# A change to a kernel

A Trainium2 kernel in raw Bass. Each change is traced through the code before it is run; then its result is given, and at the end why.

## The inputs

From the reference program:

~~~python
D_MODEL = 1024
BATCH = 1
SEQ = 512
DEPTH = 2
GRID_W = 64
CTX_LEN = 256
HEAD_DIM = 64
BRANCH_W = 256
N_BRANCH = 4
A_Q_HEADS = 4
A_KV_HEADS = 2
D_Q_HEADS = 4
D_KV_HEADS = 2
FNET_GROUPS = 4
SGU_GROUPS = 4
GROUP_W = 64
CHUNK = 128
Q_BLOCK = 128
WINDOW = 128
ROPE_BASE = 10000.0
EPS = 1e-6
KV_W = 128
IN_SIZES = (BRANCH_W, KV_W, KV_W, BRANCH_W,
            BRANCH_W, KV_W, KV_W, BRANCH_W,
            BRANCH_W, BRANCH_W,
            BRANCH_W, BRANCH_W, BRANCH_W)
IN_W = 9 * BRANCH_W + 4 * KV_W
CHUNK_2 = 64
ROPE_THETA = 10000.0
NORM_EPS = 1e-6
F32 = jnp.float32
SSM_HEAD_DIM = 64
SSM_HEADS = D_MODEL // SSM_HEAD_DIM
SSM_INNER = SSM_HEADS * SSM_HEAD_DIM
SSM_STATE = 128
SSM_GROUPS = 2
CONV_WIDTH = 4
SSM_CONV_CH = SSM_INNER + 2 * SSM_GROUPS * SSM_STATE
DIFF_HEAD_DIM = 64
DIFF_HEADS = D_MODEL // (2 * DIFF_HEAD_DIM)
DIFF_WIDTH = DIFF_HEADS * 2 * DIFF_HEAD_DIM
EVEN_SIZES = (SSM_INNER, SSM_CONV_CH, SSM_HEADS, DIFF_WIDTH, DIFF_WIDTH, DIFF_WIDTH)
def setup_inputs(seed=0):
    out = dict(first_inputs(seed))
    for name, value in second_inputs(seed + 1).items():
        if name != "x":
            out[name + "_2"] = value
    return out
def setup_inputs(seed=0):
    import zlib
    import numpy as np
    out = dict(_drawn_inputs(seed))
    spreads = {}
    factors = {'ctx': 3.239,
     'norm_w': 6.703,
     'qn_a': 8.0,
     'kn_a': 8.0,
     'qn_d': 8.0,
     'kn_d': 8.0,
     'sink_d': 8.0,
     'b_sp': 8.0,
     'b_merge': 8.0,
     'norm_mix_2': 20.873,
     'ev_conv_b_2': 58.688,
     'ev_d_skip_2': 200.0,
     'ev_gate_norm_2': 64.0,
     'ev_subln_2': 64.0,
     'od_lam_re_2': 64.0,
     'od_lam_im_2': 37.272,
     'od_log_step_2': 42.32,
     'od_b_re_2': 54.544,
     'od_b_im_2': 54.12,
     'od_c_re_2': 53.008,
     'od_c_im_2': 54.224,
     'od_d_skip_2': 64.0,
     'od_b_glu_2': 200.0,
     'od_q_norm_2': 200.0,
     'od_kv_norm_2': 200.0,
     'norm_ffn_2': 34.674,
     'norm_final_2': 186.497,
     'ev_lambdas_2': 3.704}
    for name, (base, spread) in spreads.items():
        noise = np.random.default_rng([zlib.crc32(name.encode()), seed]).standard_normal(out[name].shape)
        drawn = base * np.exp(spread * noise) if base else spread * noise
        out[name] = jnp.asarray(drawn.astype(out[name].dtype))
    for name, factor in factors.items():
        out[name] = (out[name] * factor).astype(out[name].dtype)
    return out
~~~

## The kernel

This version passes the check below. Parts that the changes do not touch are left out, as marked.

~~~python
import concourse.bass as bass
from concourse import mybir
from contextlib import ExitStack
import numpy as np
F32 = mybir.dt.float32
I32 = mybir.dt.int32
F32R = mybir.dt.float32r
ACT = mybir.ActivationFunctionType
ALU = mybir.AluOpType
AX = mybir.AxisListType
P = 128
D = 1024
KD = D // P
SEQ = 512
CTX = 256
TOK = SEQ + CTX
# ... lines 17 to 19 left out
PANEL = 256
EPS = 1e-6
NEG = -3.0e38
BANK = 512
ARENA = 53120
FFN = 2816
KF = FFN // P
HALVES = (12, 10)
SSM_HEADS = 16
NCH = SEQ // P
S5G = 32
S5J = 8
S5K = SEQ // S5J
# ... lines 33 to 42 left out
        self.at, self.n = {}, 0
# ... lines 44 to 54 left out
PACK2 = Pack([("ones", 128), ("ident", 128), ("norm_mix", 16), ("norm_ffn", 16), ("norm_final", 8),
# ... lines 56 to 61 left out
def win_jobs(l):
    tiles = TILES if l == 0 else XT_TILES
    jobs = []
    for panel, kind in enumerate(WIN_KINDS):
        if kind in ("q", "z", "u"):
            jobs += [(panel, kind, m, "dve" if kind == "q" else "act") for m in range(2)]
        elif kind == "kv":
            jobs += [(panel, "k", 0, "dve")]
            jobs += [(panel, "vt", t, "dve") for t in range(TILES)]
        else:
            jobs += [(panel, kind, t, "dve" if kind == "f" else "act") for t in range(tiles)]
    return jobs
# ... lines 74 to 80 stand in the diff
    jobs = win_jobs(0)
    p = jobs[n][0]
    odd = [j for j in range(1, len(jobs), 2) if jobs[j][0] == p]
# ... lines 84 to 99 left out
PANEL0, JOB0, DONE, SPLITS, IS_SPLIT = {}, {}, [], [], []
# ... lines 101 to 129 left out
def build(nc, xt, ctxt, cvec, pack1, pack_c, w_fnet, w_ada, w_in, w_br, w_merge, w_out,
          pos, pack2, s5_bc, ev_w_in, ev_w_out, od_w_in, w_glu, w_uq, w_ukv, od_w_out, ffn_gate, ffn_up, ffn_down, out):
    ctx = ExitStack()
    with ctx:
        def sem(name):
            return ctx.enter_context(nc.semaphore(name))
        psum = ctx.enter_context(nc.psum_tensor("psum", [P, 8 * BANK], F32))
# ... lines 137 to 150 left out
        def take(*shape, at=None):
            if at is None:
                at = where[0]
                where[0] += -(-int(np.prod(shape)) // 16) * 16
            return place(at, shape, F32)
        def parts(*shape, at):
            return [place(start, shape, F32R) for start in at]
        xT = take(KD, TOK)
# ... lines 159 to 197 left out
        ada_first = [take(KD, PANEL, at=h_at + n * 2048) for n in range(6)] + [take(KD, PANEL, at=gate_at + n * 2048) for n in range(2)]
        sq1, rs1, ts1 = take(2, TOK, at=mrg_at), take(TOK, at=mrg_at + 2 * TOK), take(2, TOK, at=mrg_at + 3 * TOK)
# ... lines 200 to 205 left out
        pk2_at = (ARENA - PACK2.n) // 16 * 16
        pk2 = take(PACK2.n, at=pk2_at)
        def c2(name, *shape):
            a, n = PACK2.at[name]
            ap = pk2[:, a:a + n]
            if len(shape) > 1:
                names = "abcd"[:len(shape)]
                ap = ap.rearrange(f"p ({' '.join(names)}) -> p {' '.join(names)}",
                                  **{x: s for x, s in zip(names[1:], shape[1:])})
            return ap
# ... lines 216 to 218 left out
        A = h_at + 2 * KD * SEQ
        S = A + 16384
        sq2, rs2, ts2 = take(2, SEQ, at=S), take(SEQ, at=S + 1024), take(2, SEQ, at=S + 1536)
# ... lines 222 to 247 left out
        hid_parts = parts(HALVES[0], SEQ, at=(A, A + HALVES[0] * SEQ))
# ... lines 249 to 251 left out
        cq = take(3, SEQ, at=A + 2048)
        ckv = take(2, SEQ, at=A + 3584)
        sbc = take(4, S5G, 16, at=A + 4608)
# ... lines 255 to 260 stand in the diff
        yg = take(4, SEQ, at=A + 15616)
        yc = take(4, SEQ, at=A + 17664)
        qm, km = take(MLAH, SEQ, at=A + 6656), take(MLAH, SEQ, at=A + 10752)
        Tm = take(S5J, S5G, 16, at=h_at)
        ublk = take(S5G, S5K, at=h_at + 4096)
# ... lines 266 to 269 left out
        ysb = take(S5J, S5G, 16, at=w_at)
        sq3, rs3 = take(2, SEQ, at=w_at), take(SEQ, at=w_at + 1024)
        pr_mla = (take(2, 2, SEQ, at=w_at), take(2, SEQ, at=w_at + 2048))
        powers = take(4, S5J, S5G, at=w_at + 4096)
        tw = take(2, S5G, 16, at=w_at + 5120)
        r8 = take(S5G, S5K, at=w_at + 4096)
# ... lines 276 to 282 stand in the diff
        ident2, ones2 = c2("ident"), c2("ones")
# ... lines 284 to 290 stand in the diff
        gemm_done = sem("gemm_done")
        done = {e: sem(f"stage_done_{e}") for e in ("pe", "act", "dve")}
        ada_loaded = [sem(f"ada_loaded{n}") for n in range(ADA_FIRST // 2)]
# ... lines 294 to 341 left out
        sub_squared = sem("sub_squared")
        sub_summed = sem("sub_summed")
        sub_var = sem("sub_var")
# ... lines 345 to 351 stand in the diff
        wt_copied = sem("wt_copied")
        wt_turned = sem("wt_turned")
        u_loaded = sem("u_loaded")
# ... lines 355 to 379 left out
        sin_ready = sem("sin_ready")
        lam_dot = sem("lam_dot")
        angle_ready = sem("angle_ready")
        y_high = sem("y_high")
        sub_std = sem("sub_std")
# ... lines 385 to 395 stand in the diff
        maxed3 = sem("maxed3")
        pos_loaded = sem("pos_loaded")
# ... lines 398 to 403 left out
        def stage_end(me, eng, count=[]):
            count.append(me)
            n = count.count(me)
            eng.drain().then_inc(done[me], 1)
# ... lines 408 to 428 left out
        def _(sp):
            sp.dma_start(sil, cvec).then_inc(c_loaded, 16)
            ada_q = [PANEL0[f"ada.{p}"] + j for p, n in enumerate(ADA_AFTER) for j in range(n)]
            def free(q):
                if q >= 2 and IS_SPLIT[q - 2]:
                    sp.wait_ge(panel_split, SPLITS[q - 2])
                elif q - 2 in ada_q:
                    sp.wait_ge(ada_weighed, ADA_BY_DVE + ada_q.index(q - 2) + 1)
                elif q >= 2:
                    sp.wait_ge(gemm_done, DONE[q - 2])
            def stream(stage, src, k, n, iters):
# ... lines 440 to 444 left out
                with sp.Fori(1, iters) as i:
                    for s in range(2):
                        if IS_SPLIT[q0]:
                            sp.wait_ge(panel_split, i * 2 + (SPLITS[q0 + s] - 2))
                        else:
                            sp.wait_ge(gemm_done, i * per + (DONE[q0 + s] - per))
# ... lines 451 to 457 left out
            sp.dma_start(xT[:, :, 0:SEQ], xt).then_inc(x_loaded, 16)
            sp.dma_start(xT[:, :, SEQ:TOK], ctxt).then_inc(x_loaded, 16)
            sp.dma_start(pk1, pack1).then_inc(pack_loaded, 16)
            ada_v = w_ada.rearrange("l (k p) n -> p l k n", p=P)
            for n in range(8):
                sp.dma_start(ada_first[n], ada_v[:, 0, :, n * PANEL:(n + 1) * PANEL]).then_inc(ada_loaded[n // 2], 16)
            sp.wait_ge(fnet_zeroed, 1)
            for l in range(DEPTH):
# ... lines 466 to 472 stand in the diff
                    q = PANEL0[f"win{l}.{p}"]
                    load_panel(q, slot_view(q % 2, KD, PANEL), win_v[:, :, p * PANEL:(p + 1) * PANEL])
                    if l == 0:
# ... lines 476 to 486 left out
                def merge_turn(i, first):
# ... lines 488 to 490 left out
                    for r in range(4):
                        if not first:
                            sp.wait_ge(gemm_done, i * 8 + (JOB0[f"merge{l}"] + 2 * r - 6))
# ... lines 494 to 553 left out
        def _(pe):
# ... lines 555 to 567 left out
            def product(dst, weights, moving, k_tiles=KD, start=True, stop=True, each=None):
                for k in range(k_tiles):
                    if each:
                        each(k)
                    mm(dst, weights(0, k), moving(0, k), start=start and k == 0, stop=False)
                    mm(dst, weights(0, k), moving(1, k), start=False, stop=False)
                    last = mm(dst, weights(1, k), moving(0, k), start=False, stop=stop and k == k_tiles - 1)
                return last
# ... lines 576 to 599 left out
            def win(l):
# ... lines 601 to 604 left out
                for n, (p, kind, m, _) in enumerate(jobs):
# ... lines 606 to 624 left out
                    last.then_inc(gemm_done, 1)
# ... lines 626 to 641 left out
            def attention(l):
                units = attention_units(l)
                base = UNITS0[l]
                def scores(u):
                    b, t, h = units[u]
                    first, n_x, _ = unit_keys(b, t)
                    if u >= 2:
                        pe.wait_ge(exped, base + u - 1)
# ... lines 650 to 656 left out
                def turn_output(g):
                    pe.wait_ge(o_scaled, base + 4 * g + 4)
# ... lines 659 to 662 left out
                def turn(u):
                    b, t, h = units[u]
                    pe.wait_ge(exped, base + u + 1)
                    if u >= 1:
                        pe.wait_ge(turned_copied, base + l + u)
                    if u >= 6 and u % 4 == 2:
                        turn_output((u - 6) // 4)
                    for j in range(len(unit_keys(b, t)[2])):
                        last = nc.tensor.transpose(psum[:, 4 * BANK + j * P:4 * BANK + (j + 1) * P],
                                                   prob[:, u % 2, j * P:(j + 1) * P], ident)
                    last.then_inc(turned, 1)
                def mix(u):
                    b, t, h = units[u]
                    blocks = unit_keys(b, t)[2]
                    pe.wait_ge(turned_copied, base + l + u + 1)
                    if u >= 2:
                        pe.wait_ge(o_scaled, base + u - 1)
# ... lines 680 to 684 left out
                for u in range(len(units) + 3):
                    if u < len(units):
                        scores(u)
                    if 0 <= u - 2 < len(units):
                        turn(u - 2)
                    if u >= 3:
                        mix(u - 3)
# ... lines 692 to 697 stand in the diff
                                  start=True, stop=True)
                last.then_inc(fnet_w, 1)
                pe.wait_ge(cs_loaded, 16 * (l + 1))
                for pr in range(2):
                    for c in range(2):
                        o = (2 * pr + c) * BANK
# ... lines 704 to 713 left out
                for pr in range(2):
                    pe.wait_ge(dft_copied, 2 * l + pr + 1)
# ... lines 716 to 732 left out
            def merge(l):
                q0 = PANEL0[f"merge{l}"]
                width = TOK if l == 0 else SEQ
                def turn(i, first):
                    for r in range(4):
                        w = split_ready(q0 + r, i=i * 4)
                        for m in range(2):
# ... lines 740 to 755 left out
                            last.then_inc(gemm_done, 1)
# ... lines 757 to 759 left out
            def wout(l):
                q0 = PANEL0[f"wout{l}"]
                def turn(i, first):
                    for s in range(2):
                        w = split_ready(q0 + s, i=i * 2)
                        for m in range(2):
                            n = 2 * s + m
                            if not first:
                                pe.wait_ge(wout_added, i * 4 + (8 * l + n - 3))
                            elif n == 0:
                                pe.wait_ge(mrg_split, KD * (l + 1))
                            o = n * 2 * BANK
                            weights = lambda part, k: w[part][:, k, m * P:(m + 1) * P]
                            last = product(psum[:, o:o + SEQ], weights, lambda part, k: mrg_parts[part][:, k, 0:SEQ])
                            if l == 0:
                                last = product(psum[:, o + SEQ:o + TOK], weights, lambda part, k: mrg_parts[part][:, k, SEQ:TOK])
                            last.then_inc(gemm_done, 1)
# ... lines 777 to 783 stand in the diff
                    pe.wait_ge(silu_ready, 1)
                    for n in range(ADA_FIRST // 2):
                        pe.wait_ge(ada_loaded[n], 32)
                        last = ada_job(2 * n, ada_first[2 * n])
# ... lines 788 to 812 left out
            def split_job(bank, w, m, src, k_tiles=KD, start=True, stop=True, each=None):
                return product(psum[:, bank * BANK:(bank + 1) * BANK], lambda part, k: w[part][:, k, m:m + P],
                               lambda part, k: src[part][:, k, :], k_tiles, start, stop, each)
            h_of = lambda k: hT[:, k, 0:SEQ]
            def ev_zx():
                q0 = PANEL0["ev_zx"]
                for n in range(20):
# ... lines 820 to 826 left out
                    split_job(n % 6, w, (n % 2) * P, h2_parts, each=norm_tile(2) if n == 0 else None).then_inc(gemm_done, 1)
# ... lines 828 to 886 left out
            def ev_qkv():
# ... lines 888 to 894 left out
                for n in range(16):
# ... lines 896 to 899 left out
                    split_job(n % 4, w, (n % 2) * P, h2_parts).then_inc(gemm_done, 1)
# ... lines 901 to 904 left out
                for n in range(16):
# ... lines 906 to 914 left out
                    last.then_inc(gemm_done, 1)
            def diff_attention():
# ... lines 917 to 927 left out
                def turn(u):
                    h, i = units[u]
                    pe.wait_ge(p2_weighted, u + 1)
                    if u >= 2:
                        pe.wait_ge(p2T_ready, u - 1)
                    for j in range(i + 1):
                        o = (4 + u % 2) * BANK + j * P
                        last = nc.tensor.transpose(psum[:, o:o + P], pr_diff[0][:, u % 2, 0, j * P:(j + 1) * P], ident2)
                    last.then_inc(turned2, 1)
# ... lines 937 to 952 left out
            def ev_out():
# ... lines 954 to 958 left out
                for s in range(2):
                    for i in range(4):
                        w = split_ready(q0 + 4 * s + i)
                        for m in range(2):
# ... lines 963 to 966 left out
                            split_job(2 * i + m, w, m * P, (y_parts, od_parts)[s], start=s == 0, stop=s == 1).then_inc(gemm_done, 1)
            def ffn_up_(n, h):
                q0 = PANEL0[f"up{n}{h}"]
                base = KF * n + h * HALVES[0]
                def turn(i, first):
                    for s in range(2):
                        w = split_ready(q0 + s, i=i * 2)
                        for m in range(2):
                            if not first:
                                pe.wait_ge((gate_silu, hid_raw)[s], i * 2 + (base + m - 1))
                            fresh = norm_tile(3 + n) if first and h == 0 and s == 0 and m == 0 else None
                            split_job(2 * s + m, w, m * P, h2_parts, each=fresh).then_inc(gemm_done, 1)
                turn(0, True)
                with pe.Fori(1, HALVES[h] // 2) as i:
# ... lines 981 to 996 stand in the diff
                    if n % 2 == 0:
                        cols_n = PANEL if n < 8 else 160
                        w = slot_view(ready(q0 + n // 2), KD, cols_n)
                    if n >= 8:
                        pe.wait_ge(od_ready, n - 7)
                    if n < 9:
                        feature_job(n % 8, w, (n % 2) * P, h_of).then_inc(gemm_done, 1)
                    else:
                        for k in range(KD):
                            last = mm(psum[64:96, BANK:2 * BANK], w[:, k, P:P + 32], hT[:, k, 0:SEQ], start=k == 0, stop=k == KD - 1)
                        last.then_inc(gemm_done, 1)
                pe.wait_ge(od_ready, 10)
                mm(psum[64:96, 2 * BANK:3 * BANK], c2("swap_mla")[64:96, 64:96], kr[64:96, :], start=True, stop=True).then_inc(kr_swapped, 1)
            def s5_weights():
# ... lines 1011 to 1020 left out
            def s5_states():
# ... lines 1022 to 1027 left out
                for turn in range(2):
                    pe.wait_ge(s5_rot_ready, turn + 1)
# ... lines 1030 to 1033 left out
            def s5_outputs():
# ... lines 1035 to 1050 left out
            def od_low():
# ... lines 1052 to 1058 left out
                for h in range(MLAH):
# ... lines 1060 to 1063 left out
                    feature_job(h % 4, w, (h % 4) * 96, lambda k: cq[:, k, :], 96, 3).then_inc(gemm_done, 1)
# ... lines 1065 to 1068 left out
                for n in range(12):
# ... lines 1070 to 1074 left out
                    if n < 8:
                        feature_job(b, w, n * P, lambda k: ckv[:, k, :], 64, 2).then_inc(gemm_done, 1)
# ... lines 1077 to 1082 left out
            def mla():
# ... lines 1084 to 1091 left out
                def turn(u):
                    h, i = units[u]
                    pe.wait_ge(p3_weighted, u + 1)
                    if u >= 2:
                        pe.wait_ge(p3T_ready, u - 1)
                    for j in range(i + 1):
                        o = (4 + u % 2) * BANK + j * P
                        last = nc.tensor.transpose(psum[:, o:o + P], pr_mla[0][:, u % 2, 0, j * P:(j + 1) * P], ident2)
                    last.then_inc(turned3, 1)
# ... lines 1101 to 1120 left out
            def od_out_():
                q0 = PANEL0["od_out"]
                def turn(i, first):
                    for s in range(2):
                        w = slot_view(turn_ready(q0 + s, i), KD, PANEL)
                        for m in range(2):
                            n = 2 * s + m
                            if not first:
                                pe.wait_ge(odout_added, i * 4 + (n - 3))
                            feature_job(n, w, m * P, lambda k: yc[:, k, :] if k < 4 else yd[:, k - 4, :]).then_inc(gemm_done, 1)
# ... lines 1131 to 1143 left out
        def _(act):
# ... lines 1145 to 1149 left out
            def norm(name, src, width):
                b, k_tiles = NORM0[name], dict(NORMS)[name]
                sq, rs, _ = NORM_AT[name]
# ... lines 1153 to 1199 left out
            def attention(l):
                units = attention_units(l)
                base = UNITS0[l]
# ... lines 1203 to 1244 left out
            def merge(l):
                width = TOK if l == 0 else SEQ
                bm = c1("b_merge", DEPTH, 4, KD)
                def turn(i, first):
                    for r in range(4):
                        for m in range(2):
                            n = 2 * r + m
                            act.wait_ge(gemm_done, i * 8 + (JOB0[f"merge{l}"] + n + 1))
                            if n >= 2 or not first:
                                act.wait_ge(merge_used, i * 8 + (32 * l + n - 1))
                            o = m * 4 * BANK
                            f(gs[:, m, 0:width], psum[:, o:o + width], ACT.Sigmoid,
                              bias=bm[:, l, r, bass.ds(i * 2 + m, 1)]).then_inc(gate_sig, 1)
# ... lines 1258 to 1298 left out
            def ssd_heads():
                def rows(h):
# ... lines 1301 to 1305 left out
                    f(eb[:, h % 2, :], bcs[:, h % 2, :], ACT.Exp).then_inc(decay_exped, 1)
                def decays(h):
# ... lines 1308 to 1310 left out
                    for c in range(NCH):
                        last = f(em[:, h % 2, c * P:(c + 1) * P], tm[:, h % 2, c * P:(c + 1) * P], ACT.Exp,
                                 bias=nacsT[:, c * 16 + h:c * 16 + h + 1])
# ... lines 1314 to 1319 left out
            def sin_cos(sin, cos):
                order(f(cos, ang, ACT.Abs))
                f(sin, ang, ACT.Sin)
                f(cos, cos, ACT.Sin, scale=-1.0, bias=c2("half_pi")).then_inc(sin_ready, 1)
            def ev_qkv():
                act.wait_ge(lam_dot, 1)
                order(f(lamw[:, 2:4], lamw[:, 0:2], ACT.Exp))
                act.wait_ge(angle_ready, 1)
                sin_cos(sind, cosd)
                for n in range(16):
                    act.wait_ge(gemm_done, JOB0["ev_qk"] + n + 1)
# ... lines 1331 to 1333 left out
                for n in range(16):
                    act.wait_ge(gemm_done, JOB0["ev_v"] + n + 1)
                    t, p = n % 4, n // 4
                    f(vd[:, t, p * PANEL:(p + 1) * PANEL], psum[:, t * BANK:t * BANK + PANEL], ACT.Copy).then_inc(v_ready, 1)
            def soft2(streams, scale, scored_max, turned_s, mixed_s, p_sem, pT_sem):
# ... lines 1339 to 1366 left out
            def subln():
                r = vd.rearrange("p c n -> p (c n)")
                for h in range(9):
                    if h < 8:
                        if h >= 2:
                            act.wait_ge(sub_summed, h - 1)
                        f(sq2[:, h % 2, 0:SEQ], qk2[:, h, :], ACT.Square).then_inc(sub_squared, 1)
# ... lines 1374 to 1379 left out
            def ffn_up_(n, h):
                base = KF * n + h * HALVES[0]
                def turn(i, first):
                    for m in range(2):
                        act.wait_ge(gemm_done, i * 4 + (JOB0[f"up{n}{h}"] + m + 1))
                        if not first:
                            act.wait_ge(hid_raw, i * 2 + (base + m - 1))
                        f(sg[:, m, :], psum[:, m * BANK:(m + 1) * BANK], ACT.Silu).then_inc(gate_silu, 1)
                    for m in range(2):
                        act.wait_ge(hid_raw, i * 2 + (base + m + 1))
                        f(hid_parts[0][:, bass.ds(i * 2 + m, 1), :].rearrange("p o n -> p (o n)"), th[:, m, :], ACT.Copy).then_inc(hid_high, 1)
# ... lines 1391 to 1396 stand in the diff
                    act.wait_ge(normed_ready, KD * i + k + 1)
                    f(h2_parts[0][:, k, :], ts2[:, k % 2, :], ACT.Copy).then_inc(h_high, 1)
# ... lines 1399 to 1412 stand in the diff
                    if n < 4:
                        f(uT[:, n, :].rearrange("p (j k) -> p j k", j=S5J), src.rearrange("p (k j) -> p j k", j=S5J), ACT.Copy).then_inc(od_ready, 1)
# ... lines 1415 to 1420 left out
            def s5_weights():
# ... lines 1422 to 1425 left out
            def s5_states():
# ... lines 1427 to 1430 left out
            def s5_outputs():
# ... lines 1432 to 1438 left out
            def od_low():
                for h in range(MLAH):
                    act.wait_ge(gemm_done, JOB0["od_low"] + h + 1)
                    f(qm[0:96, h, :], psum[0:96, (h % 4) * BANK:(h % 4 + 1) * BANK], ACT.Copy).then_inc(qm_raw, 1)
                for n in range(12):
                    act.wait_ge(gemm_done, JOB0["od_low"] + 8 + n + 1)
# ... lines 1445 to 1449 left out
            def glu():
                for m in range(4):
                    act.wait_ge(gemm_done, JOB0["glu"] + m + 1)
                    f(uT[:, m, :], psum[:, m * BANK:(m + 1) * BANK], ACT.Sigmoid, bias=c2("b_glu")[:, m:m + 1]).then_inc(glu_sig, 1)
            xs = lambda name: lambda: norm(name, xT, SEQ)
# ... lines 1455 to 1461 stand in the diff
                stage()
                stage_end("act", act)
        @block.vector
# ... lines 1465 to 1471 stand in the diff
                order(v.tensor_tensor(ada.rearrange("p l s k a -> p (l s k) a")[:, t0:t1_, :],
                                      psum[:, o:o + 2 * (t1_ - t0)].rearrange("p (m a) -> p m a", a=2),
                                      c1("b_ada")[:, t0:t1_].unsqueeze(2).broadcast_to([P, t1_ - t0, 2]), ALU.add))
            def weigh(w, j):
# ... lines 1476 to 1491 left out
            def norm_scale(l):
                order(v.scalar_tensor_tensor(out=asc[:, l], in0=ada[:, l, 1], scalar=1.0,
                                             in1=c1("norm_w", DEPTH, KD)[:, l, :].unsqueeze(2).broadcast_to([P, KD, 2]),
                                             op0=ALU.add, op1=ALU.mult))
            def norm(name, width, dim):
                b, k_tiles = NORM0[name], dict(NORMS)[name]
                n = NORMI[name]
# ... lines 1499 to 1513 stand in the diff
                    norm_scale(0)
                def low(k):
                    dve.wait_ge(shifted, KD * l + k + 1)
                    for a, (lo, hi) in enumerate(((0, SEQ), (SEQ, TOK))):
                        last = v.scalar_tensor_tensor(out=h_parts[1][:, k, lo:hi], in0=ts1[:, k % 2, lo:hi], scalar=ada[:, l, 0, k, a:a + 1],
                                                      in1=h_parts[0][:, k, lo:hi].bitcast(F32), op0=ALU.add, op1=ALU.subtract)
# ... lines 1520 to 1530 left out
            def split_merged(l):
                width = TOK if l == 0 else SEQ
                for k in range(KD):
                    dve.wait_ge(mrg_high, KD * l + k + 1)
                    v.tensor_tensor(mrg_parts[1][:, k, 0:width], mrg[:, k, 0:width], mrg_parts[0][:, k, 0:width].bitcast(F32),
                                    ALU.subtract).then_inc(mrg_split, 1)
            def win(l):
                at = -1
                for n, (p, kind, m, e) in enumerate(win_jobs(l)):
# ... lines 1540 to 1547 left out
                    dve.wait_ge(gemm_done, JOB0[f"win{l}.0"] + n + 1)
# ... lines 1549 to 1559 left out
                if l == 0:
                    dve.wait_ge(win_free["act"], sum(1 for j in win_jobs(0) if j[3] == "act"))
                    dve.wait_ge(ada_summed, ADA_BY_DVE + sum(ADA_AFTER))
# ... lines 1563 to 1594 left out
            def attention(l):
                units = attention_units(l)
                base = UNITS0[l]
                def maxes(u):
                    b, t, h = units[u]
                    first, n_x, blocks = unit_keys(b, t)
# ... lines 1601 to 1626 left out
                def gates(g, u):
                    b, t, _ = units[4 * g]
# ... lines 1629 to 1659 left out
            def merge(l):
                width = TOK if l == 0 else SEQ
                def turn(i):
                    for r in range(4):
                        for m in range(2):
                            n = 2 * r + m
                            dve.wait_ge(gate_sig, i * 8 + (32 * l + n + 1))
                            y = psum[:, (m * 4 + 2) * BANK:(m * 4 + 2) * BANK + width]
                            acc = mrg[:, bass.ds(i * 2 + m, 1), 0:width].rearrange("p o n -> p (o n)")
                            if r == 0:
                                v.tensor_tensor(acc, gs[:, m, 0:width], y, ALU.mult).then_inc(merge_used, 1)
                            else:
                                v.tensor_tensor(tmp[:, m, 0:width], gs[:, m, 0:width], y, ALU.mult).then_inc(merge_used, 1)
                                dve.wait_ge(merge_used, i * 8 + (32 * l + n + 1))
                                if r > 1:
                                    dve.wait_ge(merge_added, i * 6 + (24 * l + 2 * (r - 2) + m + 1))
                                v.tensor_tensor(acc, acc, tmp[:, m, 0:width], ALU.add).then_inc(merge_added, 1)
# ... lines 1677 to 1736 left out
            def angles(inv):
                dve.wait_ge(pos_loaded, 16)
                order(v.tensor_copy(ang, posi.bitcast(I32)))
                order(v.tensor_scalar(ang, ang, inv, None, ALU.mult))
                reduce_angle(ang, cnt)
# ... lines 1742 to 1832 left out
            def soft2(streams, scale, scored_s, max_s, p_s, weight_s, turned_s, mixed_s, used_s):
# ... lines 1834 to 1839 left out
                def maxes(u):
# ... lines 1841 to 1847 left out
                    v.tensor_scalar(c, c, -scale, None, ALU.mult).then_inc(max_s, 1)
# ... lines 1849 to 1876 left out
            def subln():
# ... lines 1878 to 1882 left out
                for h in range(9):
# ... lines 1884 to 1889 left out
                    if h >= 1:
                        dve.wait_ge(od_high, h)
                        v.tensor_tensor(od_parts[1][:, h - 1, :], qk2[:, h - 1, :], od_parts[0][:, h - 1, :].bitcast(F32), ALU.subtract).then_inc(od_split, 1)
                for n in range(KD):
                    dve.wait_ge(gemm_done, JOB0["ev_out"] + KD + n + 1)
                    v.tensor_tensor(xT[:, n, 0:SEQ], psum[:, n * BANK:(n + 1) * BANK], xT[:, n, 0:SEQ], ALU.add)
            def residual(stage, per, banks, signal, iters):
                with dve.Fori(0, iters) as i:
                    for n in range(banks):
                        dve.wait_ge(gemm_done, i * per + (JOB0[stage] + n + 1))
                        x = xT[:, bass.ds(i * banks + n, 1), 0:SEQ].rearrange("p o n -> p (o n)")
                        v.tensor_tensor(x, psum[:, n * BANK:(n + 1) * BANK], x, ALU.add).then_inc(signal, 1)
            def ffn_up_(n, h):
                base = KF * n + h * HALVES[0]
                tile = lambda part, i, m: hid_parts[part][:, bass.ds(i * 2 + m, 1), :].rearrange("p o n -> p (o n)")
                def turn(i):
                    for m in range(2):
                        dve.wait_ge(gate_silu, i * 2 + (base + m + 1))
                        dve.wait_ge(gemm_done, i * 4 + (JOB0[f"up{n}{h}"] + 2 + m + 1))
                        v.tensor_tensor(th[:, m, :], sg[:, m, :], psum[:, (2 + m) * BANK:(3 + m) * BANK], ALU.mult).then_inc(hid_raw, 1)
                    for m in range(2):
                        dve.wait_ge(hid_high, i * 2 + (base + m + 1))
                        v.tensor_tensor(tile(1, i, m), th[:, m, :], tile(0, i, m).bitcast(F32), ALU.subtract).then_inc(hid_ready, 1)
# ... lines 1913 to 1923 stand in the diff
                dve.wait_ge(s5_step, 1)
                order(tt(S(1), c2("lam_re"), S(0), ALU.mult))
                order(tt(S(2), c2("lam_im"), S(0), ALU.mult))
                reduce_angle(S(2), S(7))
                dve.drain().then_inc(s5_arg, 1)
                dve.wait_ge(s5_phase, 1)
# ... lines 1930 to 1936 left out
                order(tt(S(12), S(10), c2("lam_re"), ALU.mult))
                order(tt(S(13), S(9), c2("lam_im"), ALU.mult))
                order(tt(S(12), S(12), S(13), ALU.add))
                mul(14, 12, 11)
                order(tt(S(12), S(9), c2("lam_re"), ALU.mult))
# ... lines 1942 to 1947 stand in the diff
                order(ts(sbc[:, 2], sbc[:, 2], cols[:, 20:21], None, ALU.mult))
                def by_factor(re_out, im_out, re, im, c, s, t_a, t_b):
                    order(tt(t_a, re, c, ALU.mult))
                    order(tt(t_b, im, s, ALU.mult))
                    order(tt(re_out, t_a, t_b, ALU.subtract))
# ... lines 1953 to 1968 left out
                wide = lambda c, n: powers[:, c, n, :].unsqueeze(2).broadcast_to([P, S5G, 16])
                for n in range(S5J):
                    order(tt(tw[:, 0], sbc[:, 0], wide(2, n), ALU.mult))
                    order(tt(tw[:, 1], sbc[:, 1], wide(3, n), ALU.mult))
                    order(tt(W[:, :, S5J - 1 - n, :], tw[:, 0], tw[:, 1], ALU.add))
# ... lines 1974 to 1979 stand in the diff
                order(tt(tw.rearrange("p a g h -> p (a g h)")[r, 0:SEQ], psum[r, 2 * BANK:3 * BANK], sinm[r], ALU.mult))
                order(tt(kr[r], kr[r], cosm[r], ALU.mult))
                order(tt(kr[r], kr[r], tw.rearrange("p a g h -> p (a g h)")[r, 0:SEQ], ALU.add))
# ... lines 1983 to 2013 stand in the diff
                flat = lambda a: a.rearrange("p g k -> p (g k)")
                tt = v.tensor_tensor
                rot = psum[:, 4 * BANK:8 * BANK].rearrange("p (g k) -> p g k", g=S5G)
                dve.wait_ge(s5_rotated, 1)
                order(tt(zz, s_in, ct, ALU.mult))
# ... lines 2019 to 2026 left out
            def s5_outputs():
# ... lines 2028 to 2061 left out
        def _(pool):
            g = nc.gpsimd
            g.memset(wf, 0.0).then_inc(fnet_zeroed, 1)
            g.memset(zero, 0.0).then_inc(zeroed, 1)
            pool.wait_ge(zeroed, 1)
            def split(s, n, raw_slot, loads, number):
                raw, high, low = ring[:, raw_slot, 0:n], w_parts[0][:, s, 0:n], w_parts[1][:, s, 0:n]
                pool.wait_ge(panel_loaded[raw_slot], loads)
                g.tensor_tensor(high, raw, zero.broadcast_to([P, n]), ALU.add).then_inc(panel_high, 1)
                pool.wait_ge(panel_high, number)
                g.tensor_tensor(low, raw, high.bitcast(F32), ALU.subtract).then_inc(panel_split, 1)
            def splits(stage, n, count):
# ... lines 2074 to 2077 left out
                for t in range(2):
                    if used:
                        pool.wait_ge(gemm_done, DONE[used[t]])
                    split((number - 1 + t) % 2, n, *panel(q0 + t), number + t)
                even = count - count % 2
                with pool.Fori(1, even // 2) as i:
                    for t in range(2):
                        q = q0 + t
                        pool.wait_ge(gemm_done, i * (2 * per) + (DONE[q] - 2 * per))
                        split((number - 1 + t) % 2, n, q % 2, i * 16 + panel(q)[1], i * 2 + (number + t))
                if count % 2:
                    q = q0 + even
                    pool.wait_ge(gemm_done, DONE[q - 2])
                    split((number - 1) % 2, n, *panel(q), SPLITS[q])
            for l in range(DEPTH):
                for q in [PANEL0[f"win{l}.{p}"] for p in range(11)]:
                    before = [b for b in range(q) if IS_SPLIT[b]][-2:]
                    if len(before) == 2:
                        pool.wait_ge(gemm_done, DONE[before[0]])
# ... lines 2097 to 2146 left out
def tables1(i):
# ... lines 2148 to 2154 left out
    c2, s2 = dft(CTX)
# ... lines 2156 to 2177 left out
def tables2(i):
# ... lines 2179 to 2187 left out
    inv_mla = np.zeros(P, np.float32)
    inv_mla[64:96] = np.tile(inv(16), 2)
    sign16 = np.zeros(P, np.float32)
    sign16[64:96] = np.repeat([-1, 1], 16)
    sel = np.zeros((P, 16, P), np.float32)
    for h in range(16):
        sel[h, h] = 1
# ... lines 2195 to 2248 left out
~~~

## The check

Each version is built for the chip and then run in the instruction-level simulator with its race detector on. The run must end, and the outputs must be finite and agree with the reference within bounds. A version can fail by a data race, a semaphore race, a deadlock, NaN or inf, wrong values, a read of memory that it has not written, or a refusal by the build. The simulator fills memory that was never written with NaN and refuses most reads of bytes that still belong to an earlier tile. The race detector takes semaphore waits and drains, with what follows from them, as order. Queue order serves between TensorE's matmuls and transposes, except in the row-tile case below; on another engine it does not order a compute instruction's write after an earlier compute instruction's read, whatever the distance. It also counts as data races, when nothing orders them, two engines on one PSUM bank and 32-partition quadrant, reads included; two matmuls from different row tiles of one tiling mode into one bank and quadrant; and two Pool instructions in which different Q7 cores both read or both write the same 16 partitions, the cores being counted from each operand's start partition. A wait on an engine's compute instruction covers its earlier compute instructions. Most reads of SBUF or PSUM bytes last written under another tensor's name are refused, padding included.

## Change 1, to the kernel above

~~~diff
--- before.py
+++ after.py
@@ -74,7 +74,7 @@
 def per_panel(jobs, panels):
     return [sum(1 for j in jobs if j[0] == p) for p in range(panels)]
 ADA_FIRST = 8
-ADA_AFTER = [2] * 7 + [1] * 2 + [0] * 2
+ADA_AFTER = [0, 2, 2, 2, 2, 3, 3, 2, 0, 0, 0]
 ADA_GROUP = [[ADA_FIRST + sum(ADA_AFTER[:p]) + j for j in range(n)] for p, n in enumerate(ADA_AFTER)]
 ADA_BY_DVE = ADA_FIRST // 2
 def ada_at(n):
@@ -255,6 +255,7 @@
         W = take(S5G, S5J, 16, at=A + 6656)
         V = take(S5G, S5J, 16, at=A + 10752)
         s5v = take(24, S5G, at=A + 14848)
+        phase_tmp = take(2, S5G * S5K // 2, at=pk2_at + -(-PACK2.at["sel"][0] // 16) * 16)
         ct, st = take(S5G, S5K, at=A + 15616), take(S5G, S5K, at=A + 17664)
         zz = take(S5G, S5K, at=A + 6656)
         z2 = take(S5G, S5K, at=A + 8704)
@@ -276,7 +277,7 @@
         k7 = take(SEQ, at=w_at + 6144)
         kr, cosm, sinm = (take(SEQ, at=w_at + 6656 + n * SEQ) for n in range(3))
         assert max(A + 19712, S + 3072) <= pk2_at
-        NORM_AT = {name: (sq1, rs1, ts1) if name in ("l0", "l1") else (sq3, rs3, None) if name in ("q", "kv") else (sq2, rs2, ts2)
+        NORM_AT = {name: (sq1, rs1, ts1) if name in ("l0", "l1") else (sq3, rs3, None) if name in ("mix1", "q", "kv") else (sq2, rs2, ts2)
                    for name, _ in NORMS}
         u_dram = nc.dram_tensor("u_steps", (SEQ, SEQ), F32, kind="Internal").ap()
         ident, ones = c1("ident"), c1("ones")
@@ -284,7 +285,7 @@
         c_loaded = sem("c_loaded")
         x_loaded = sem("x_loaded")
         pack_loaded = sem("pack_loaded")
-        fnet_zeroed = sem("fnet_zeroed")
+        fnet_zeroed, fnet_loaded = sem("fnet_zeroed"), sem("fnet_loaded")
         panel_loaded = [sem("panel_loaded0"), sem("panel_loaded1")]
         br_loaded = [sem(f"br_loaded{r}") for r in range(4)]
         out_stored = sem("out_stored")
@@ -345,7 +346,6 @@
         od_split = sem("od_split")
         gate_silu = sem("gate_silu")
         hid_raw = sem("hid_raw")
-        down_added = sem("down_added")
         od_ready = sem("od_ready")
         kr_swapped = sem("kr_swapped")
         k7_summed = sem("k7_summed")
@@ -385,11 +385,11 @@
         sub_scaled = sem("sub_scaled")
         od_high = sem("od_high")
         hid_high = sem("hid_high")
-        normed_ready = sem("normed_ready")
-        h_high = sem("h_high")
         s5_step = sem("s5_step")
         s5_arg = sem("s5_arg")
         s5_phase = sem("s5_phase")
+        normed_ready = sem("normed_ready")
+        h_high = sem("h_high")
         s5_skipped = sem("s5_skipped")
         glu_sig = sem("glu_sig")
         maxed2 = sem("maxed2")
@@ -466,7 +466,7 @@
                 for pr in range(2):
                     for g in range(2):
                         sp.dma_start(wf[64 * g:64 * g + 64, l, pr, 64 * g:64 * g + 64],
-                                     w_fnet[l, 2 * pr + g]).then_inc(pack_loaded, 16)
+                                     w_fnet[l, 2 * pr + g]).then_inc(fnet_loaded, 16)
             for l in range(DEPTH):
                 win_v = w_in[l].rearrange("(k p) n -> p k n", p=P)
                 for p in range(11):
@@ -692,6 +692,7 @@
                 pe.wait_ge(turned_copied, base + l + len(units))
                 turn_output(len(units) // 4 - 1).then_inc(turned, 1)
             def fourier(l):
+                pe.wait_ge(fnet_loaded, 16 * 8)
                 for pr in range(2):
                     for c, m in enumerate(("cos_c", "nsin_c")):
                         last = mm(psum[:, 7 * BANK + (2 * pr + c) * P:7 * BANK + (2 * pr + c + 1) * P], c1(m), wf[:, l, pr, :],
@@ -777,7 +778,7 @@
                 turn(0, True)
                 with pe.Fori(1, 2) as i:
                     turn(i, False)
-            pe.wait_ge(pack_loaded, 16 * 9)
+            pe.wait_ge(pack_loaded, 16)
             for l in range(DEPTH):
                 norm(f"l{l}", TOK)
                 if l == 0:
@@ -981,16 +982,13 @@
                     turn(i, False)
             def ffn_down_(n, h):
                 q0 = PANEL0[f"down{n}{h}"]
-                base = KD * (2 * n + h)
-                def turn(i, first):
+                def turn(i):
                     for m in range(2):
                         w = split_ready(q0 + m, HALVES[h], P, i * 2)
-                        if not first:
-                            pe.wait_ge(down_added, i * 2 + (base + m - 1))
-                        split_job(m, w, 0, hid_parts, HALVES[h]).then_inc(gemm_done, 1)
-                turn(0, True)
-                with pe.Fori(1, KD // 2) as i:
-                    turn(i, False)
+                        product(psum[:, bass.ds(i * 2 * BANK + m * BANK, BANK)], lambda part, k: w[part][:, k, :],
+                                lambda part, k: hid_parts[part][:, k, :], HALVES[h]).then_inc(gemm_done, 1)
+                with pe.Fori(0, KD // 2) as i:
+                    turn(i)
             def od_in():
                 q0 = PANEL0["od_in"]
                 for n in range(10):
@@ -1391,6 +1389,15 @@
                 turn(0, True)
                 with act.Fori(1, HALVES[h] // 2) as i:
                     turn(i, False)
+            def s5_factors():
+                order(f(s5v[:, 0, :], c2("log_step"), ACT.Exp))
+                act.drain().then_inc(s5_step, 1)
+                act.wait_ge(s5_arg, 1)
+                f(s5v[:, 3, :], s5v[:, 1, :], ACT.Exp)
+                f(s5v[:, 4, :], s5v[:, 1, :], ACT.Exp, scale=8.0)
+                order(f(s5v[:, 6, :], s5v[:, 2, :], ACT.Abs))
+                f(s5v[:, 5, :], s5v[:, 2, :], ACT.Sin)
+                f(s5v[:, 6, :], s5v[:, 6, :], ACT.Sin, scale=-1.0, bias=c2("half_pi")).then_inc(s5_phase, 1)
             def split_norm(name, i):
                 norm(name, xT, SEQ)
                 for k in range(KD):
@@ -1399,14 +1406,6 @@
             def od_in():
                 act.wait_ge(angle_ready, 2)
                 sin_cos(sinm, cosm)
-                order(f(s5v[:, 0, :], c2("log_step"), ACT.Exp))
-                act.drain().then_inc(s5_step, 1)
-                act.wait_ge(s5_arg, 1)
-                f(s5v[:, 3, :], s5v[:, 1, :], ACT.Exp)
-                f(s5v[:, 4, :], s5v[:, 1, :], ACT.Exp, scale=8.0)
-                order(f(s5v[:, 6, :], s5v[:, 2, :], ACT.Abs))
-                f(s5v[:, 5, :], s5v[:, 2, :], ACT.Sin)
-                f(s5v[:, 6, :], s5v[:, 6, :], ACT.Sin, scale=-1.0, bias=c2("half_pi")).then_inc(s5_phase, 1)
                 for n in range(10):
                     act.wait_ge(gemm_done, JOB0["od_in"] + n + 1)
                     src = psum[:, (n % 8) * BANK:(n % 8 + 1) * BANK]
@@ -1455,7 +1454,7 @@
             nothing = lambda: None
             for stage in (lambda: (split_norm("mix0", 0), ev_zx()), ssd_prep, nothing, ssd_heads, lambda: norm("gate", xbc, SEQ), ev_qkv,
                           lambda: soft2(2, 0.125, maxed2, turned2, mixed2, p2_ready, p2T_ready), subln,
-                          lambda: (split_norm("ffn0", 1), ffn_up_(0, 0)), nothing, lambda: ffn_up_(0, 1), nothing, xs("mix1"), od_in, s5_weights, s5_states, s5_outputs,
+                          lambda: (split_norm("ffn0", 1), ffn_up_(0, 0)), nothing, lambda: ffn_up_(0, 1), s5_factors, xs("mix1"), od_in, s5_weights, s5_states, s5_outputs,
                           lambda: norm("q", cq, SEQ), lambda: norm("kv", ckv, SEQ), od_low,
                           lambda: soft2(1, 96 ** -0.5, maxed3, turned3, mixed3, p3_ready, p3T_ready), glu, nothing,
                           lambda: (split_norm("ffn1", 2), ffn_up_(1, 0)), nothing, lambda: ffn_up_(1, 1), nothing, xs("final")):
@@ -1465,7 +1464,7 @@
         def _(dve):
             v = nc.vector
             order = Order(dve, dve_order)
-            dve.wait_ge(pack_loaded, 16 * 9)
+            dve.wait_ge(pack_loaded, 16)
             dve.wait_ge(x_loaded, 32)
             def modulation(p0, p1, o):
                 t0, t1_ = 2 * p0, 2 * p1
@@ -1499,15 +1498,17 @@
                 rs = NORM_AT[name][1]
                 if name == "l0":
                     dve.wait_ge(silu_ready, 1)
-                    for j in range(ADA_BY_DVE):
-                        dve.wait_ge(ada_loaded[j], 32)
-                        weigh(ada_first[2 * j + 1], j)
+                    dve.wait_ge(ada_loaded[0], 32)
+                    weigh(ada_first[1], 0)
                 dve.wait_ge(summed, b + k_tiles)
                 v.tensor_scalar(rs[:, 0:width], psum[:, 0:width], 1.0 / dim, EPS, ALU.mult, ALU.add).then_inc(var_ready, 1)
                 dve.wait_ge(std_ready, n + 1)
                 order(v.reciprocal(rs[:, 0:width], rs[:, 0:width]))
             def scale(l):
                 if l == 0:
+                    for j in range(1, ADA_BY_DVE):
+                        dve.wait_ge(ada_loaded[j], 32)
+                        weigh(ada_first[2 * j + 1], j)
                     dve.wait_ge(ada_first_done, 1)
                     dve.wait_ge(ada_summed, ADA_BY_DVE)
                     modulation(0, ADA_FIRST, 7 * BANK + 64)
@@ -1913,11 +1914,7 @@
                         dve.wait_ge(hid_ready, i * 2 + (base + m + 1))
                 with dve.Fori(0, HALVES[h] // 2) as i:
                     turn(i)
-            def ffn_down_(n, h):
-                residual(f"down{n}{h}", 2, 2, down_added, KD // 2)
-            def od_in():
-                angles(c2("inv_mla"))
-                dve.drain().then_inc(angle_ready, 1)
+            def s5_factors():
                 S = lambda n: s5v[:, n, :]
                 tt, ts = v.tensor_tensor, v.tensor_scalar
                 mul = lambda o, a, b: order(tt(S(o), S(a), S(b), ALU.mult))
@@ -1942,6 +1939,41 @@
                 order(tt(S(13), S(10), c2("lam_im"), ALU.mult))
                 order(tt(S(12), S(12), S(13), ALU.subtract))
                 mul(15, 12, 11)
+                order(v.tensor_copy(S(18), S(6)))
+                order(v.tensor_copy(S(19), S(5)))
+                def square():
+                    order(tt(S(20), S(18), S(18), ALU.mult))
+                    order(tt(S(21), S(19), S(19), ALU.mult))
+                    order(tt(S(22), S(18), S(19), ALU.mult))
+                    order(tt(S(18), S(20), S(21), ALU.subtract))
+                    order(v.tensor_scalar(S(19), S(22), 2.0, None, ALU.mult))
+                for _ in range(3):
+                    square()
+                order(v.memset(ct[:, :, 0:1], 1.0))
+                order(v.memset(st[:, :, 0:1], 0.0))
+                n = 1
+                while n < S5K:
+                    by = lambda a: S(a).unsqueeze(2).broadcast_to([P, S5G, n])
+                    t_a, t_b = (phase_tmp[:, a, 0:S5G * n].rearrange("p (g k) -> p g k", g=S5G) for a in range(2))
+                    for out_, a, b, op in ((ct, 18, 19, ALU.subtract), (st, 19, 18, ALU.add)):
+                        order(tt(t_a, ct[:, :, 0:n], by(a), ALU.mult))
+                        order(tt(t_b, st[:, :, 0:n], by(b), ALU.mult))
+                        order(tt(out_[:, :, n:2 * n], t_a, t_b, op))
+                    square()
+                    n *= 2
+            def ffn_down_(n, h):
+                if (n, h) == (0, 1):
+                    s5_factors()
+                with dve.Fori(0, KD // 2) as i:
+                    for m in range(2):
+                        dve.wait_ge(gemm_done, i * 2 + (JOB0[f"down{n}{h}"] + m + 1))
+                        x = xT[:, bass.ds(i * 2 + m, 1), 0:SEQ].rearrange("p o n -> p (o n)")
+                        v.tensor_tensor(x, psum[:, bass.ds(i * 2 * BANK + m * BANK, BANK)], x, ALU.add)
+            def od_in():
+                angles(c2("inv_mla"))
+                dve.drain().then_inc(angle_ready, 1)
+                S = lambda n: s5v[:, n, :]
+                tt, ts = v.tensor_tensor, v.tensor_scalar
                 dve.wait_ge(sbc_loaded, 16)
                 order(ts(cols[:, 20:21], c2("sgn_c"), -1.0, None, ALU.mult))
                 order(ts(sbc[:, 1], sbc[:, 1], c2("sgn_c"), None, ALU.mult))
@@ -1974,6 +2006,7 @@
                     order(tt(tw[:, 0], sbc[:, 2], wide(0, n), ALU.mult))
                     order(tt(tw[:, 1], sbc[:, 3], wide(1, n), ALU.mult))
                     order(tt(V[:, :, n, :], tw[:, 0], tw[:, 1], ALU.subtract))
+                dve.wait_ge(sin_ready, 2)
                 order(ts(sinm, sinm, c2("sign16"), None, ALU.mult))
                 dve.wait_ge(kr_swapped, 1)
                 r = slice(64, 96)
@@ -1983,31 +2016,6 @@
             def s5_weights():
                 dve.wait_ge(k7_summed, 1)
                 v.tensor_copy(k7, psum[:, 0:BANK]).then_inc(k7_ready, 1)
-                S = lambda n: s5v[:, n, :]
-                tt = v.tensor_tensor
-                order(v.tensor_copy(S(18), S(6)))
-                order(v.tensor_copy(S(19), S(5)))
-                def square():
-                    order(tt(S(20), S(18), S(18), ALU.mult))
-                    order(tt(S(21), S(19), S(19), ALU.mult))
-                    order(tt(S(22), S(18), S(19), ALU.mult))
-                    order(tt(S(18), S(20), S(21), ALU.subtract))
-                    order(v.tensor_scalar(S(19), S(22), 2.0, None, ALU.mult))
-                for _ in range(3):
-                    square()
-                order(v.memset(ct[:, :, 0:1], 1.0))
-                order(v.memset(st[:, :, 0:1], 0.0))
-                n = 1
-                while n < S5K:
-                    by = lambda a: S(a).unsqueeze(2).broadcast_to([P, S5G, n])
-                    t_a = powers.rearrange("p c j g -> p (c j g)")[:, 0:S5G * n].rearrange("p (g k) -> p g k", g=S5G)
-                    t_b = tw.rearrange("p a g h -> p (a g h)")[:, 0:S5G * n].rearrange("p (g k) -> p g k", g=S5G)
-                    for out_, a, b, op in ((ct, 18, 19, ALU.subtract), (st, 19, 18, ALU.add)):
-                        order(tt(t_a, ct[:, :, 0:n], by(a), ALU.mult))
-                        order(tt(t_b, st[:, :, 0:n], by(b), ALU.mult))
-                        order(tt(out_[:, :, n:2 * n], t_a, t_b, op))
-                    square()
-                    n *= 2
                 order(v.tensor_copy(r8, s5v[:, 4, :].unsqueeze(2).broadcast_to([P, S5G, S5K])))
                 order(v.memset(r8[:, :, 0:1], 0.0))
             def s5_states():
~~~

### Trace

1. Hunks in order.
- `ADA_AFTER`: the ada panels are redistributed over the eleven `win0` panels.
- `phase_tmp`: [2, 1024] floats placed over `sel` in `pk2`.
- `NORM_AT`: `mix1` moves from `sq2`/`rs2` to `sq3`/`rs3`.
- Semaphores: `fnet_loaded` is added, `down_added` is removed, and two declarations move.
- SP: the eight `wf` loads count on `fnet_loaded`. PE waits for them in `fourier`. The `pack_loaded` waits of PE and DVE drop to 16.
- PE `ffn_down_`: runs over eight PSUM banks at a register offset, with no `down_added` wait.
- ACT: `s5_factors` is split from `od_in` and runs in the former `nothing` stage of down01.
- DVE `norm`/`scale`: three of the four first `weigh` calls move later.
- DVE: `s5_factors` plus the `ct`/`st` doubling runs before the down01 residual; `od_in` gains `wait_ge(sin_ready, 2)`; `s5_weights` loses the doubling.

2. `ADA_AFTER`. The old sum is 7·2 + 2·1 = 16. The new sum is 0+2+2+2+2+3+3+2 = 16. So `ADA_BY_DVE + sum(ADA_AFTER)` stays 20, and the ring parity after `win0` is unchanged.
Can three ada panels in a row lock two ring slots? In a group a1, a2, a3 after panel p, a1 takes the slot of the panel before p. By `free`, a2 takes p's slot after `panel_split` or `gemm_done`, and a3 waits for `ada_weighed` of a1. DVE weighs a1 before a3, so loading and weighing advance alternately.
Zero groups already existed, at p = 9 and 10. A two-job panel has only one odd job, and the old list already gave panel 0 two ada panels. The rest of `ada_at` is left out. No fault is shown here.

3. `wf`. `for l in range(DEPTH)`, `pr`, `g` gives 2·2·2 = 8 DMAs at 16 each, so `fnet_loaded` ends at 128, and `pe.wait_ge(fnet_loaded, 16 * 8)` waits for the full total. A partial count would be unsafe by the Trainium skill's DMA page, but this is not partial.
Zero fill precedes the loads through `sp.wait_ge(fnet_zeroed, 1)`. The printed reader of `wf` is the `mm` in `fourier`, placed after the wait. `pack_loaded` at 16 is one complete load of `pk1`. An ACT wait on it, if any, lies in lines left out; the printed waits agree.

4. First `weigh` calls. DVE now does j = 0 in `norm`, and j = 1, 2, 3 at the head of `scale(0)`. Does anything earlier need all four? `norm` waits for `summed` from PE and `std_ready` from ACT, and PE runs `norm` before its own ada jobs. PE's sums therefore wait for DVE without DVE waiting for those sums inside `norm`.
In `scale`, the three calls come before `wait_ge(ada_summed, ADA_BY_DVE)`, so the count of four is reachable. `ada_first` shares bytes with `h_at`, but the scaled `h` can only follow `modulation`, which follows `ada_first_done` and `ada_summed`. The scratch of `weigh` is left out.

5. `ffn_down_` on PE. The destination is `i * 2 * BANK + m * BANK`: trip 0 uses banks 0 and 1, trip 1 banks 2 and 3, trip 3 banks 6 and 7. Each product is 512 fp32 columns, exactly one 2 KiB bank, and each first product sets `start`.
Is the removed `down_added` wait still needed? No bank repeats within a stage, so there is no reader of an older result to wait for. DVE reads bank 2i+m after `gemm_done >= i*2 + JOB0 + m + 1`, increments made by the last matmul of that bank. At i = 3, m = 1 the target is JOB0 + 8, the eighth increment.
While PE fills bank 2i+m+1, DVE reads another bank, so the collision rule of the Trainium skill's PSUM page is kept. The previous and next users of the banks belong to other stages; the stage-entry waits are left out, while `stage_end` drains and signals.

6. The DVE residual writes eight different `xT` tiles, each read and written by its own instruction. Nothing in the loop reads another trip's tile. The lost increments had one printed waiter, the PE wait removed with them. `stage_end` drains before signalling.

7. `s5_factors` between ACT and DVE. ACT writes S(0), drains and raises `s5_step`. DVE waits for 1, computes S(1) and S(2), drains and raises `s5_arg`. ACT writes S(3) to S(6) and raises `s5_phase`, for which DVE waits. Both now sit in the down01 stage: the ACT list has up00, nothing, up01, `s5_factors`, mix1.
Could DVE's delay hang PE? PE no longer waits for DVE in this stage, and Pool advances by `gemm_done` and SP by `panel_split`. The condition `(n, h) == (0, 1)` holds once, so every target of 1 is met once.

8. Space at the new time. `s5v` is A+14848 to A+15616, `ct` runs to A+17664 and `st` to A+19712. `hid_parts` are two times 12·512 = 6144 floats from A, ending at A+12288, so the live input of down01 is clear of them. `sg` and `th` belong to the finished up stage.

9. Survival of `ct`/`st` until `s5_states`. `sq2` starts at S = A+16384, `rs2` at A+17408 and `ts2` at A+17920, all inside `ct`/`st`. The old `mix1` would have destroyed the tables. The `NORM_AT` hunk puts it at `w_at`, `w_at + 1024`.
Is `w_at` free then? `ct`/`st` are not there, and the `powers`, `tw` and `kr` ranges are written in `od_in`, after `mix1`. The down01 weights have been consumed once DVE has passed the last `gemm_done`. The `q` and `kv` norms already use this pair without `ts`.
In `od_in` the printed buffers include `sbc` to A+6656, `W` to A+10752, `V` to A+14848 and `sinm`/`cosm` above `w_at`; none of these reaches A+15616. The places of `ang`, `cnt` and `posi` are left out. `posi` has a single-count wait of 16 in both uses, so an overlap with `st` would spoil it, but no printed line places it there.

10. Doubling. At n = 1, `t_a` has 32 floats; at n = 8, 256; at the last n = 32, 32·32 = 1024, exactly the row of `phase_tmp`. The outputs cover columns 1, then 2–3, up to 32–63. Column 0 comes from the memsets. Every step passes through `order`, so the reads of `t_a`/`t_b` and their overwriting are ordered.
`phase_tmp` is written before it is read. Its 2048 floats equal `sel`'s 16·128. If `sel` is the last entry, rounding up ends exactly at ARENA, since `pk2_at` is rounded down from ARENA − n and both ARENA and 2048 are multiples of 16. Whether it is last is left out. `sel` serves the head broadcasts, stages earlier.

11. `od_in` on DVE. Previously `s5_phase` also covered the rope sines, because ACT issued them first. That cover is gone, and `dve.wait_ge(sin_ready, 2)` replaces it before `sinm` is scaled. The increments are one in `ev_qkv` and one here. The increment sits on the cosine, and by the check's rule the wait covers the earlier sine.
S(14), S(15) and S(3) to S(6) remain in `s5v`. The doubling changes only S(18) to S(22); later reads of those in lines left out cannot be tested.

12. `s5_weights` on DVE keeps `k7` and `r8`. `r8` reads S(4), untouched since ACT wrote it. It overlays `powers` as before, and `powers`/`tw` no longer serve as scratch there.

13. No printed line gives a certain fault. The riskiest new access is the read of `ct`/`st` in `s5_states`, two stages further from its writer than before. It closes on `(sq3, rs3, None) if name in ("mix1", "q", "kv")`. What remains open is the placement of the rope buffers and of `sel`. The forecast is that the version passes, with wrong values from an overlap as the main risk.

Verdict before the run: it passes the check (chance of passing: 66 in 100).

### Result

The version passed the check.

## Why change 1 passed

A near version read memory that it had not written, or went out of bounds:

~~~text
RuntimeError: Attempt to read data for sbuf tensor columns44512_109 (id: 222) accessed memory that's potentially conflicting with
  - columns45280_56 (line 145, 
~~~

From that version to this one:

~~~diff
--- before.py
+++ after.py
@@ -278,5 +278,5 @@
         kr, cosm, sinm = (take(SEQ, at=w_at + 6656 + n * SEQ) for n in range(3))
         assert max(A + 19712, S + 3072) <= pk2_at
-        NORM_AT = {name: (sq1, rs1, ts1) if name in ("l0", "l1") else (sq3, rs3, None) if name in ("q", "kv") else (sq2, rs2, ts2)
+        NORM_AT = {name: (sq1, rs1, ts1) if name in ("l0", "l1") else (sq3, rs3, None) if name in ("mix1", "q", "kv") else (sq2, rs2, ts2)
                    for name, _ in NORMS}
         u_dram = nc.dram_tensor("u_steps", (SEQ, SEQ), F32, kind="Internal").ap()
~~~

The place most easily broken is the life of `ct` and `st`. Change 1 fills them in `s5_factors`, at the head of the down01 stage. `mix1` then runs before `s5_states` reads them. With `A` as base, `ct` covers A+15616 to A+17664 and `st` A+17664 to A+19712. `S = A + 16384`, so `sq2` (A+16384 to A+17408) and `rs2` (A+17408 to A+17920) lie across both tables. The line that keeps them is `(sq3, rs3, None) if name in ("mix1", "q", "kv")`: `mix1` squares and scales at `w_at` instead.

The near version differs only there: its list was `("q", "kv")`, so `mix1` used `sq2`/`rs2`. Its message reports a read through `columns44512_109` that conflicts with `columns45280_56`. The names differ by 768, which is 24·32, the size of `s5v`, and also the distance from `s5v` (A+14848) to `ct` (A+15616) and from there to `S`. So the pair is likely `ct` read over bytes last written as `sq2`. The message as printed is cut off and does not name the variables.

The deciding rule is the check's: most reads of bytes last written under another tensor's name are refused. In the passing kernel before the change, the doubling stood in `s5_weights`, after `mix1`.

The trace in hindsight. The forecast was right. Step 9 decided it: it found `sq2`, `rs2` inside `ct`/`st` and named the `NORM_AT` line that the near version lacks.

One slip, in step 13: "two stages further from its writer than before". The writer moved from `s5_weights` to the down01 stage; the ACT list reads `s5_factors`, `mix1`, `od_in`, `s5_weights`, so the move is three stages.

The other recounts hold: 16 ada panels, 8·16 = 128, eight banks, 32·32 = 1024.

Steps 2, 3, 4, 5, 9, 10 and 11 rested partly on left-out lines. The pass settles, for the simulator, the open doubts about `posi` and the angle buffers, the place of `sel`, the ada ring and later reads of S(18) to S(22). It settles nothing about the chip.

To carry over. When a change computes a table earlier, list every stage now lying between its writer and its reader, and compare the scratch ranges of each, a norm's included, with the table's range.
